# A change to a kernel

A Trainium2 kernel in raw Bass. Each change is traced through the code before it is run; then its result is given, and at the end why.

## The inputs

From the reference program:

~~~python
D_MODEL = 2048
BATCH = 1
SEQ = 256
DEPTH = 2
DEC_BATCH = 1
DEC_SEQ = 64
PAST_LEN = 256
CHUNK = 64
N_A = (DEPTH + 1) // 2
N_C = DEPTH // 2
EPS = 1e-6
RET_HEADS = 8
RET_DK = 128
RET_DV = 128
RET_WIDTH = RET_HEADS * RET_DV
POOL_WINDOWS = (2, 4, 8, 16)
POOL_GROUPS = 4
POOL_WIDTH = D_MODEL // 2
POOL_GROUP_DIM = POOL_WIDTH // POOL_GROUPS
POOL_BUF = max(POOL_WINDOWS) - 1
IN_A = 2 * RET_HEADS * RET_DK + 2 * RET_WIDTH + POOL_WIDTH
ML_HEADS = 8
ML_DK = 128
ML_DV = 256
ML_QK = ML_HEADS * ML_DK
ML_V = ML_HEADS * ML_DV
ML_CONV = 4
IN_C = 2 * ML_QK + 2 * ML_V + 2 * ML_HEADS
D_FF = 5632
FFN_CONV = 3
kernel_name = 'streaming_retention_pool_mlstm_convffn'
_drawn_inputs = setup_inputs
def setup_inputs(seed: int = 0) -> dict:
    key = jax.random.key(seed)
    ks = iter(jax.random.split(key, 40))
    nrm = lambda shape, scale: scale * jax.random.normal(next(ks), shape, jnp.float32)
    return {
        'x_prompt': nrm((BATCH, SEQ, D_MODEL), 1.0),
        'x_sample': nrm((DEC_BATCH, DEC_SEQ, D_MODEL), 1.0),
        'state_ret': nrm((N_A, DEC_BATCH, RET_HEADS, RET_DK, RET_DV), 0.3),
        'cache_pool': nrm((N_A, DEC_BATCH, POOL_BUF, POOL_WIDTH), 1.0),
        'state_mlstm_C': nrm((N_C, DEC_BATCH, ML_HEADS, ML_DK, ML_DV), 0.3),
        'state_mlstm_n': nrm((N_C, DEC_BATCH, ML_HEADS, ML_DK), 0.3),
        'state_mlstm_m': nrm((N_C, DEC_BATCH, ML_HEADS), 1.0),
        'cache_mlstm_conv': nrm((N_C, DEC_BATCH, ML_CONV - 1, 2 * ML_QK), 1.0),
        'cache_ffn_conv': nrm((DEPTH, DEC_BATCH, FFN_CONV - 1, D_FF), 1.0),
        'norm_mix': 1.0 + nrm((DEPTH, D_MODEL), 0.02),
        'norm_ffn': 1.0 + nrm((DEPTH, D_MODEL), 0.02),
        'norm_final': 1.0 + nrm((D_MODEL,), 0.02),
        'w_in_a': nrm((N_A, D_MODEL, IN_A), D_MODEL ** -0.5),
        'w_pool': nrm((N_A, POOL_GROUPS, POOL_GROUP_DIM, POOL_GROUP_DIM), POOL_GROUP_DIM ** -0.5),
        'pool_scale': 1.0 + nrm((N_A, POOL_WIDTH), 0.1),
        'w_out_a': nrm((N_A, RET_WIDTH + POOL_WIDTH, D_MODEL), (RET_WIDTH + POOL_WIDTH) ** -0.5),
        'w_in_c': nrm((N_C, D_MODEL, IN_C), D_MODEL ** -0.5),
        'conv_c_w': nrm((N_C, ML_CONV, 2 * ML_QK), 0.5),
        'conv_c_b': nrm((N_C, 2 * ML_QK), 0.01),
        'b_i': nrm((N_C, ML_HEADS), 0.1),
        'b_f': jnp.linspace(3.0, 6.0, ML_HEADS, dtype=jnp.float32)[None, :] + nrm((N_C, ML_HEADS), 0.1),
        'ml_norm': 1.0 + nrm((N_C, ML_V), 0.02),
        'w_out_c': nrm((N_C, ML_V, D_MODEL), ML_V ** -0.5),
        'w_up': nrm((DEPTH, D_MODEL, D_FF), D_MODEL ** -0.5),
        'w_gate': nrm((DEPTH, D_MODEL, D_FF), D_MODEL ** -0.5),
        'ffn_conv_w': nrm((DEPTH, FFN_CONV, D_FF), 0.6),
        'ffn_conv_b': nrm((DEPTH, D_FF), 0.01),
        'w_down': nrm((DEPTH, D_FF, D_MODEL), D_FF ** -0.5),
    }
def setup_inputs(seed=0):
    import zlib
    import numpy as np
    out = dict(_drawn_inputs(seed))
    spreads = {}
    factors = {'norm_final': 2.91, 'ml_norm': 7.11, 'ffn_conv_b': 7.157}
    for name, (base, spread) in spreads.items():
        noise = np.random.default_rng([zlib.crc32(name.encode()), seed]).standard_normal(out[name].shape)
        drawn = base * np.exp(spread * noise) if base else spread * noise
        out[name] = __import__('jax').numpy.asarray(drawn.astype(out[name].dtype))
    for name, factor in factors.items():
        out[name] = (out[name] * factor).astype(out[name].dtype)
    return out
~~~

## The kernel

This version passes the check below. Parts that the changes do not touch are left out, as marked.

~~~python
from contextlib import ExitStack, contextmanager
import numpy as np
import concourse.bass as bass
from concourse import mybir
F32 = mybir.dt.float32
F32R = mybir.dt.float32r
ALU = mybir.AluOpType
ACT = mybir.ActivationFunctionType
P = 128
D_MODEL, SEQ, DEC_SEQ, PAST_LEN = 2048, 256, 64, 256
T = SEQ + DEC_SEQ
HEADS, DK = 8, 128
RET_DV, ML_DV = 128, 256
# ... lines 14 to 19 left out
RING = 4
UK, UM = 4, 2
UW = UK * UM * P
WIDE_LO = 512 - T
FIRST = 2 * UM * P
AHEAD = RING - 1
U_HEADS = 0
U_POOL = U_HEADS + HEADS * 8
U_OUTA = U_POOL + POOL_GROUPS * 4
U_FFN0 = U_OUTA + KT // UM * 4
FFN_UNITS = FT // UM * 8 + KT // UM * FT // UK
U_ML = U_FFN0 + FFN_UNITS
U_GATES = U_ML + 4
GATE_UNITS = 2
U_OUTC = U_ML + GATE_UNITS + HEADS * 12
U_FFN1 = U_OUTC + KT // UM * 4
UNITS = U_FFN1 + FFN_UNITS
# ... lines 37 to 49 left out
        self.at, self.width = {}, 0
    def add(self, name, width):
        self.at[name] = (self.width, width)
# ... lines 53 to 67 left out
class Count:
    def __init__(self, sem):
        self.sem, self.base, self.n, self.i, self.per = sem, 0, 0, None, 0
    def inc(self, ins):
        ins.then_inc(self.sem, 1)
        self.n += 1
    def value(self):
        known = self.base + self.n
        return known if self.i is None else self.i * self.per + known
# ... lines 77 to 88 left out
class Unit:
    def __init__(self, first, i=None, per=0):
        assert per % RING == 0
        self.first, self.i, self.per = first, i, per
        self.slot = first % RING
    def plus(self, k):
        return Unit(self.first + k, self.i, self.per)
    def number(self, add=0):
        return self.first + add if self.i is None else self.i * self.per + (self.first + add)
    def turn(self, scale, add):
        known = self.first // RING * scale + add
        return known if self.i is None else self.i * (self.per // RING * scale) + known
    @property
    def exists(self):
        return self.first < UNITS
def trunk_kernel(nc, x_in, weights, w_pool_in, cols_in, consts_in, ret_tables_in, ret_state_in, ml_state_in,
                 y_out, ret_out, pool_out, c_out, m_out, conv_out, ffn_out, m_scratch):
    with ExitStack() as ctx:
        def sb(name, width, dt=F32, parts=P):
            return ctx.enter_context(nc.sbuf_tensor(name, [parts, width], dt))
        def sem(name):
            return ctx.enter_context(nc.semaphore(name))
# ... lines 111 to 113 left out
        w_hi, w_lo = sb("w_hi", RING * UW, F32R), sb("w_lo", RING * UW, F32R)
# ... lines 115 to 117 left out
        sq_sum, sq_one = sb("sq_sum", T), sb("sq_one", T)
# ... lines 119 to 137 left out
        first_sq = work[:, heads_only + 6 * T:heads_only + 6 * T + 16 * T]
# ... lines 139 to 155 left out
        QE = 3 + SEQ + 3 + DEC_SEQ
        QW = QE - 3
        TP = 3 * P
        QP = SEQ + 3 + P
        VW = ML_DV + 1
        qk_ext = piece(2 * QE, restart=True)
        qk_pad, qk_tanh = piece(2 * QP), piece(2 * QW)
        qk = qk_pad.rearrange("p (m t) -> p m t", m=2)[:, :, 0:QW]
        conv_rows = piece(16 * 2 * 3)
        g_rows, g_pair, g_tok = piece(TP), piece(TP), piece(TP)
# ... lines 166 to 171 left out
        iw_b, q_iw = piece(DEC_SEQ), piece(P)
        kw_tok = piece(TP)
        vm_pad, vm_tok = piece(2 * TP), piece(3 * VW)
# ... lines 175 to 189 left out
        def first_part(k):
            return slice(k * FIRST, (k + 1) * FIRST)
# ... lines 192 to 202 left out
        mk_blocks = blocks_kv[:, 0:TP].rearrange("p (n s a) -> p n s a", n=3, s=4)
        mv_blocks = blocks_kv.rearrange("p (e n s a) -> p e n s a", e=2, n=3, s=4)
        h_blocks = num_sq.rearrange("p (n e f a) -> p e n f a", n=3, e=2, f=4)
        k_rows = kw_tok.rearrange("p (n c) -> p n c", n=3)
        v_rows = vm_tok.rearrange("p (n c) -> p n c", n=3)[:, :, 0:ML_DV].rearrange("p n (e c) -> p e n c", e=2)
# ... lines 208 to 212 left out
        def two(ap, width=T):
            return ap.rearrange("p (m t) -> p m t", m=2)
# ... lines 215 to 218 left out
        def high(ap, t):
            return ap[:, bass.ds(t * 2 * T, T)]
        def low(ap, t):
            return ap[:, bass.ds(t * 2 * T + T, T)]
        def highs(ap, t):
            return two(ap[:, bass.ds(t * 2 * T, 4 * T)], 2 * T)[:, :, 0:T]
        def lows(ap, t):
            return two(ap[:, bass.ds(t * 2 * T, 4 * T)], 2 * T)[:, :, T:2 * T]
# ... lines 227 to 233 left out
        gb = ctx.enter_context(nc.psum_tensor("gb", [P, 4, 512], F32))
        ab = ctx.enter_context(nc.psum_tensor("ab", [P, 4, 512], F32))
        rt_halves = ab[:, 3, 0:HALF], ab[:, 2, 0:HALF]
        def bank(b, m):
            return gb[:, 2 * b + m, 0:T]
        def banks(b):
            return gb[:, 2 * b:2 * b + 2, 0:T]
        def lows_of(b):
            return gb[:, 2 * b:2 * b + 2, T:T + WIDE_LO]
        left_bank = ab[:, 1, :].rearrange("p (u c) -> p u c", u=2)
        def both(ap):
            return ap.unsqueeze(1).to_broadcast([P, 2, T])
        def sems(text):
            return [sem(name) for name in text.split()]
# ... lines 248 to 253 stand in the diff
            "mix_loaded cols_loaded con_loaded w_pool_loaded ret_table_loaded ret_s0_loaded c_loaded")
        ret_stored, c_stored, y_stored, rows_stored = sems("ret_stored c_stored y_stored rows_stored")
        hi_ready, lo_ready, unit_used, pair_taken = sems("hi_ready lo_ready unit_used pair_taken")
        a_hi_ready, a_ready, sq_done, pool_step = sems("a_hi_ready a_ready sq_done pool_step")
        norm_sum, norm_std, rt_ready = sems("norm_sum norm_std rt_ready")
        first_squares, first_sum, last_added, last_squares, z_ready, rt_half = sems(
            "first_squares first_sum last_added last_squares z_ready rt_half")
        dve_step, = sems("dve_step")
        qk_raw, qk_ready, ret_intra, v_tok_ready, ret_state, mix_ready = sems(
            "qk_raw qk_ready ret_intra v_tok_ready ret_state mix_ready")
        ret_scores, ret_summed, ret_sq_sum = sems("ret_scores ret_summed ret_sq_sum")
        v_turned, v_tok_act, k_turned, k_tok_ready, k_tok_act, gate_ready = sems(
            "v_turned v_tok_act k_turned k_tok_ready k_tok_act gate_ready")
        gate_tanh, ret_sq, ret_std, mix_hi = sems("gate_tanh ret_sq ret_std mix_hi")
        b_ready, = sems("b_ready")
        pooled_ready, pool_summed, pool_hi = sems("pooled_ready pool_summed pool_hi")
        conv_ready, up_ready, f_ready, gelu_ready, up_hi = sems("conv_ready up_ready f_ready gelu_ready up_hi")
        gates_dve, gates_act, gates_turned, gates_tok = sems(
            "gates_dve gates_act gates_turned gates_tok")
        rows_in_dram, m_loaded = sems("rows_in_dram m_loaded")
        qk_conv, qk_tanh_ready, qk_silu, late_ready, iw_ready, dw_ready, ml_intra, vm_tok_ready = sems(
            "qk_conv qk_tanh_ready qk_silu late_ready iw_ready dw_ready ml_intra vm_tok_ready")
        mk_turned, mk_tok_ready, mk_tok_act, vm_tok_act, h_placed, h_placed_act = sems(
            "mk_turned mk_tok_ready mk_tok_act vm_tok_act h_placed h_placed_act")
        ml_scores, vm_turned, ml_summed, num_sq_ready, ml_state, ml_var, ml_std, ml_rs = sems(
            "ml_scores vm_turned ml_summed num_sq_ready ml_state ml_var ml_std ml_rs")
        h_ready, h_turned, o_tanh_ready, ml_y, ml_y_hi, ml_b_ready = sems(
            "h_ready h_turned o_tanh_ready ml_y ml_y_hi ml_b_ready")
        y_ready, y_ready_pool, rt_copied, last_half = sems(
            "y_ready y_ready_pool rt_copied last_half")
        gate_scaled, left_summed, left_turned, left_placed, left_added, squares_before = sems(
            "gate_scaled left_summed left_turned left_placed left_added squares_before")
        def ffn_blocks(unit0, pair0):
            out, f = [], 0
            for k in BLOCKS:
                down_unit, down_pair = unit0 + 4 * k, pair0 + k
                out.append((f, k, unit0, pair0, down_unit, down_pair))
                unit0, pair0, f = down_unit + KT // UM * (k // UK), down_pair + KT // UM, f + k
# ... lines 292 to 294 left out
        def _(sp):
            def load(u):
                if u.i is not None or u.first >= RING:
                    sp.wait_ge(lo_ready, u.number(1 - RING))
                sp.dma_start(raw[:, u.slot * UW:(u.slot + 1) * UW],
                             weights[bass.ds(u.number(), 1)].rearrange("o p n -> p (o n)"))\
                    .then_inc(raw_loaded[u.slot], 16)
# ... lines 302 to 310 left out
            def load_first(k):
                sp.dma_start(raw[:, first_part(k)], weights[k // 2][:, (k % 2) * FIRST:(k % 2 + 1) * FIRST])\
# ... lines 313 to 356 left out
            def load_m(h):
                sp.dma_start(m_b, m_scratch[bass.ds(h, 1)].to_broadcast([P, TP])).then_inc(m_loaded, 16)
            def ml_load(h, j, i=None):
                load(Unit(U_ML + GATE_UNITS + 12 + j) if i is None else Unit(U_ML + GATE_UNITS + 24 + j, i, 12))
                if j == 2 and i is None:
                    sp.wait_ge(gates_dve, 3)
                    sp.wait_ge(gates_act, 4)
                    sp.dma_start(m_scratch, g_rows[0:HEADS, :]).then_inc(rows_in_dram, 16)
# ... lines 365 to 403 left out
        def _(pool):
            step = Count(pool_step)
            def add_square(t, sem_, at):
                pool.wait_ge(pool_step, step.value())
                pool.wait_ge(sem_, at)
                pool.wait_ge(cols_loaded, 16)
                step.inc(nc.gpsimd.tensor_tensor(sq_one[:], tile(x, t), tile(x, t), ALU.mult))
                pool.wait_ge(pool_step, step.value())
                step.inc(nc.gpsimd.tensor_tensor(sq_sum[:], sq_sum[:], sq_one[:], ALU.add))
            def squares(norm, pair, pairs=KT // 2):
                if norm > 1:
                    pool.wait_ge(norm_sum, norm)
                step.inc(nc.gpsimd.memset(sq_sum[:], 0.0))
                with counted(pool, pairs, [(step, 4)]) as i:
                    for m in range(2):
# ... lines 419 to 426 stand in the diff
            pool.wait_ge(rt_half, 1)
            for first, last in ((0, 4), (4, 10)):
                y = y_piece(z, 0, first, last).rearrange("p (k t) -> p k t", k=last - first)
                nc.gpsimd.tensor_tensor(y, y, rt[:, 0:HALF].unsqueeze(1).to_broadcast([P, last - first, HALF]),
                                        ALU.mult).then_inc(y_ready_pool, 1)
        @block.tensor
        def _(pe):
            def unit(u, kg, groups, act, b, taken=None, outs=UM):
                pe.wait_ge(lo_ready, u.number(1))
                if kg == 0 and taken is not None:
                    pe.wait_ge(pair_taken, taken)
                for m in range(outs):
                    for k in range(UK):
                        at = u.slot * UW + (k * outs + m) * P
                        hi, lo = high(act, kg * UK + k), low(act, kg * UK + k)
                        for n, (w, v) in enumerate(((w_hi, hi), (w_hi, lo), (w_lo, hi))):
                            last = nc.tensor.matmul(bank(b, m), w[:, at:at + P], v,
                                                    start=kg == k == n == 0,
                                                    stop=kg == groups - 1 and k == UK - 1 and n == 2)
                last.then_inc(unit_used, 1)
            def left_of(u, q, quads, act, out):
                for k in range(UK):
                    t = (q * UK + k) * 2 * T + T + WIDE_LO
                    w = w_hi[:, u.slot * UW:(u.slot + 2) * UW].rearrange("p (u k c) -> p u k c", u=2, k=UK)
                    last = nc.tensor.matmul(out, act[:, t:t + P], w[:, :, k, :], start=q == k == 0,
                                            stop=q == quads - 1 and k == UK - 1)
                return last
            def wide_quad(u, q, quads, act, taken, group, apart=0, fresh=None, out=left_bank):
                final, low_first = q == quads - 1, q % 2 == 1
                if q == 0:
                    if fresh is not None:
                        pe.wait_ge(fresh[0], fresh[1] + fresh[2])
                    pe.wait_ge(hi_ready, u.number(2))
                    pe.wait_ge(left_turned, group)
                    left_of(u, 0, quads, act, out)
                def next_left():
# ... lines 463 to 466 left out
                    pe.wait_ge(hi_ready, u.number(4))
# ... lines 468 to 470 left out
                def high_weights(p, ms=range(UM)):
                    if q == 0:
                        pe.wait_ge(pair_taken, taken + p)
                    for m in ms:
                        for k in range(UK):
                            at, t = u.plus(p).slot * UW + (k * UM + m) * P, (q * UK + k) * 2 * T
                            last = nc.tensor.matmul(gb[:, 2 * p + m, :], w_hi[:, at:at + P], act[:, t:t + 512],
                                                    start=q == k == 0, stop=final and low_first and k == UK - 1)
                    if low_first:
                        last.then_inc(unit_used, 1)
                def low_weights(p, ms=range(UM)):
                    pe.wait_ge(lo_ready, u.number(p + 1))
                    for m in ms:
                        for k in range(UK):
# ... lines 485 to 487 left out
                    if not low_first:
                        last.then_inc(unit_used if UM - 1 in ms else last_half, 1)
# ... lines 490 to 510 left out
            def first_norm():
                pe.wait_ge(con_loaded, 16)
                pe.wait_ge(first_sum, 1)
                small(ab[:, 0, 0:T], ones, first_sq[:, 0:T]).then_inc(norm_sum, 1)
            def norm(k):
                pe.wait_ge(sq_done, k)
                small(ab[:, 0, 0:T], ones, sq_sum[:]).then_inc(norm_sum, 1)
# ... lines 518 to 556 left out
            def head(h, i):
                for j in range(8):
                    q, kg = divmod(j, 4)
                    unit(Unit(16 + j, i, 8), kg, 4, a, q, i * 2 + (q + 3))
# ... lines 561 to 567 left out
            def first_units():
                for k in range(UK):
                    hi, lo, at = high(a, k), low(a, k), first_part(k).start
# ... lines 571 to 573 left out
                    else:
                        pe.wait_ge(a_ready, k // 2 + 1)
                        pe.wait_ge(hi_ready, k // 2 + 1)
                    for m in range(2 * UM):
                        for n, v in enumerate((hi, lo)):
                            nc.tensor.matmul(gb[:, m, 0:T], w_hi[:, at + m * P:at + (m + 1) * P], v,
                                             start=k == n == 0, stop=False)
                    if k % 2 == 0:
                        pe.wait_ge(first_w, k // 2 + 1)
                    else:
                        pe.wait_ge(lo_ready, k // 2 + 1)
                    for m in range(2 * UM):
                        last = nc.tensor.matmul(gb[:, m, 0:T], w_lo[:, at + m * P:at + (m + 1) * P], hi,
# ... lines 587 to 598 stand in the diff
                if j == 0:
                    first_norm()
                if j == 2:
                    ret_scores_of(0)
                if j == 4:
                    ret_sums(0)
# ... lines 605 to 611 left out
            for p in range(POOL_GROUPS):
                for kg in range(4):
                    j = 4 * p + kg
                    unit(Unit(U_POOL + j), kg, 4, a, p % 2, PR_POOL + p - 1)
# ... lines 616 to 628 left out
            def ffn(unit0, pair0, k_norm, a_base, f_base, group, last=False):
                for n, (f, k, u0, p0, down_u, down_p) in enumerate(ffn_blocks(unit0, pair0)):
                    done = 0
                    if n == 0:
                        for q in range(4):
                            wide_quad(Unit(u0 + 2 * q), q, 4, a, p0 - 1, group, fresh=(a_ready, a_base, 2))
# ... lines 635 to 642 left out
                    quads = k // UK
# ... lines 644 to 657 left out
            def gate_unit(g):
                u = Unit(U_GATES + g)
                pe.wait_ge(lo_ready, u.number(1))
# ... lines 661 to 666 left out
                last.then_inc(unit_used, 1)
# ... lines 668 to 672 left out
            def ml_scores_of(h):
# ... lines 674 to 678 left out
                small(ab[:, 2, TP:4 * P], k[:, s:s + P], q[:, s:s + P]).then_inc(ml_scores, 1)
            def ml_sums(h):
# ... lines 681 to 694 left out
                small(ab[:, 1, VW:2 * VW - P], k2, v2[:, P:VW]).then_inc(ml_summed, 1)
            for j in range(4):
                pe.wait_ge(a_ready, 16 + 2 * j + 2)
# ... lines 698 to 702 left out
            for j in range(8):
                q, kg = divmod(j, 4)
# ... lines 705 to 709 left out
            def ml_head(h, j, u, b):
                q, kg = divmod(j, 4)
# ... lines 712 to 740 left out
        def _(act):
            def split(u):
                if not u.exists:
                    return
                act.wait_ge(raw_loaded[u.slot], u.turn(16, 16))
                if u.i is not None or u.first >= RING:
                    act.wait_ge(unit_used, u.number(1 - RING))
                at = u.slot * UW
                nc.scalar.activation(w_hi[:, at:at + UW], raw[:, at:at + UW], ACT.Copy).then_inc(hi_ready, 1)
# ... lines 750 to 783 left out
            def ret_mix(h):
                act.wait_ge(mix_ready, h + 1)
                act.wait_ge(cols_loaded, 16)
                nc.scalar.activation(high(b, h), mix, ACT.Copy).then_inc(mix_hi, 1)
# ... lines 788 to 803 left out
            def first_upper(k):
# ... lines 805 to 809 left out
                nc.scalar.activation(w_hi[:, at], raw[:, at], ACT.Copy).then_inc(hi_ready if k % 2 else first_w_hi, 1)
# ... lines 811 to 813 left out
            for q in range(4):
# ... lines 815 to 822 left out
                nc.scalar.activation(first_sq[:, q * 4 * T:(q + 1) * 4 * T], x[:, q * 4 * T:(q + 1) * 4 * T],
                                     ACT.Square).then_inc(first_squares, 1)
# ... lines 825 to 885 left out
            def ffn_upper(g, t):
                act.wait_ge(up_ready, g + 1)
                act.wait_ge(cols_loaded, 16)
                nc.scalar.activation(highs(b, t), two(up), ACT.Copy).then_inc(up_hi, 1)
# ... lines 890 to 895 left out
            def ffn(unit0, pair0, k_norm, g0, weight, next_weight, group):
# ... lines 897 to 949 left out
                else:
                    act.wait_ge(pair_taken, down_p + KT // UM - 1)
                    z_of(KT // UM - 2)
            ffn(U_FFN0, PR_FFN0, 1, 0, "ffn0", "mix1", OUT_GROUPS)
            H8 = slice(0, HEADS)
            def gates(j):
                if j == 0:
                    act.wait_ge(gates_dve, 1)
                    nc.scalar.activation(g_u[H8, :], g_e[H8, :], ACT.Exp, scale=-1.0).then_inc(gates_act, 1)
                if j == 1:
                    act.wait_ge(gates_dve, 2)
                    nc.scalar.activation(g_l[H8, :], g_b[H8, :], ACT.Ln).then_inc(gates_act, 1)
                if j == 2:
                    act.wait_ge(gates_dve, 3)
                    nc.scalar.activation(g_pair[64:64 + HEADS, 0:T], g_e[H8, :], ACT.Exp, scale=-1.0)
                    nc.scalar.activation(g_rows[H8, T:T + 1], cols[H8, COL["m0"]:COL["m0"] + 1], ACT.Exp,
                                         bias=g_m[H8, 3:4]).then_inc(gates_act, 1)
                    nc.scalar.activation(g_pair[32:32 + HEADS, 0:SEQ], g_pair[H8, 0:SEQ], ACT.Exp,
                                         bias=g_m[H8, 2:3])
                    nc.scalar.activation(g_pair[32:32 + HEADS, SEQ:T], g_pair[H8, SEQ:T], ACT.Exp,
                                         bias=g_m[H8, 3:4]).then_inc(gates_act, 1)
            def qk_tanh_of(h):
                act.wait_ge(qk_conv, h + 1)
                nc.scalar.activation(two(qk_tanh, QW), qk, ACT.Tanh, scale=0.5).then_inc(qk_tanh_ready, 1)
# ... lines 974 to 999 left out
            def ml_squares(h):
                act.wait_ge(ml_summed, h + 1)
                nc.scalar.activation(blocks(num_sq, ML_DV), ab[:, 0:3, 0:ML_DV], ACT.Square).then_inc(num_sq_ready, 1)
# ... lines 1003 to 1096 left out
        def _(dve):
            step = Count(dve_step)
            V = nc.vector
            def own():
                dve.wait_ge(dve_step, step.value())
            def split(u):
                if not u.exists:
                    return
                dve.wait_ge(hi_ready, u.number(1))
                at = u.slot * UW
                if u.i is None and U_GATES <= u.first < U_GATES + GATE_UNITS:
                    r, w = (v[:, at:at + UW].rearrange("p (k c) -> p k c", k=2 * UK)[:, :, P // 2:P] for v in (raw, w_hi))
                    V.tensor_tensor(w, r, w.bitcast(F32), ALU.subtract).then_inc(lo_ready, 1)
                    return
                V.tensor_tensor(w_lo[:, at:at + UW], raw[:, at:at + UW], w_hi[:, at:at + UW].bitcast(F32),
                                ALU.subtract).then_inc(lo_ready, 1)
            def a_lower(p, weight, ready):
# ... lines 1114 to 1118 left out
                last.then_inc(a_ready, 1)
# ... lines 1120 to 1123 left out
            def used(u_last):
                dve.wait_ge(unit_used, u_last)
# ... lines 1126 to 1141 left out
            def add_wide_to_x(p, b, units, taken):
# ... lines 1143 to 1146 left out
                V.tensor_tensor(two(tiles(x, p * 2))[:, :, 0:WIDE_LO], lows_of(b),
                                two(tiles(x, p * 2))[:, :, 0:WIDE_LO], ALU.add).then_inc(pair_taken, 1)
# ... lines 1149 to 1227 left out
            def pool_steps(j, units, then=None):
                used(units)
                if j:
                    dve.wait_ge(pool_summed, j)
                taken, b = PR_POOL + j + 1, j % 2
                j = POOL_GROUPS - 1 - j
                ext, dst, other = two(pool_ext, EXT), two(pool_a, EXT), two(pool_b, EXT)
                s0 = POOL_BUF + SEQ + POOL_BUF
                src = banks(b)
                V.tensor_copy(ext[:, :, POOL_BUF + SEQ:s0],
                              cols[:, COL["pool_hist"] + 2 * j * POOL_BUF:COL["pool_hist"] + 2 * (j + 1) * POOL_BUF]
                              .rearrange("p (m t) -> p m t", m=2))
                V.tensor_tensor(ext[:, :, POOL_BUF:POOL_BUF + SEQ], src[:, :, 0:SEQ], both(rt[:])[:, :, 0:SEQ],
                                ALU.mult)
                V.tensor_tensor(ext[:, :, s0:EXT], src[:, :, SEQ:T], both(rt[:])[:, :, SEQ:T], ALU.mult)\
                    .then_inc(pair_taken, 1)
                dve.wait_ge(pair_taken, taken)
                if then:
                    then()
                rows = pool_rows[:, 4 * j * POOL_BUF:4 * (j + 1) * POOL_BUF]\
                    .rearrange("p (m g t) -> p m g t", m=2, g=2)
                V.tensor_copy(rows[:, :, 0, :], ext[:, :, SEQ:SEQ + POOL_BUF])
                V.tensor_copy(rows[:, :, 1, :], ext[:, :, EXT - POOL_BUF:EXT])
                src, width = ext, EXT
                for level in range(j + 1):
                    shift = 1 << level
                    width -= shift
                    step.inc(V.tensor_tensor(dst[:, :, 0:width], src[:, :, shift:shift + width],
                                             src[:, :, 0:width], ALU.add))
                    own()
                    src, dst, other = dst, other, dst
                w = 2 << j
                p0, d0 = POOL_BUF - w + 1, s0 - w + 1
                fix = con[:, CON["pool_fix"] + 16 * j:CON["pool_fix"] + 16 * (j + 1)]
                step.inc(V.tensor_tensor(src[:, :, p0:p0 + 16], src[:, :, p0:p0 + 16],
                                         fix.unsqueeze(1).to_broadcast([P, 2, 16]), ALU.mult))
                own()
                V.scalar_tensor_tensor(two(pooled)[:, :, 0:SEQ], src[:, :, p0:p0 + SEQ], 1.0 / w,
                                       ext[:, :, POOL_BUF:POOL_BUF + SEQ], ALU.mult, ALU.subtract)
                V.scalar_tensor_tensor(two(pooled)[:, :, SEQ:T], src[:, :, d0:d0 + DEC_SEQ], 1.0 / w,
                                       ext[:, :, s0:EXT], ALU.mult, ALU.subtract).then_inc(pooled_ready, 1)
            def pool_lower(j):
                dve.wait_ge(pool_hi, j + 1)
                for m in range(2):
                    t = HEADS + 2 * j + m
                    V.scalar_tensor_tensor(low(b, t), ab[:, 2 + m, 0:T], col("pool_scale", 0, 2 * (POOL_GROUPS - 1 - j) + m),
                                           high(b, t).bitcast(F32), ALU.mult, ALU.subtract).then_inc(b_ready, 1)
            def first_lower(k):
# ... lines 1276 to 1279 left out
                V.scalar_tensor_tensor(low(a, k), tile(x, k), col("mix0", k), high(a, k).bitcast(F32),
                                       ALU.mult, ALU.subtract).then_inc(a_ready if k % 2 else first_a, 1)
                if k % 2:
                    dve.wait_ge(hi_ready, k // 2 + 1)
# ... lines 1284 to 1286 left out
                V.tensor_tensor(w_lo[:, at], raw[:, at], w_hi[:, at].bitcast(F32), ALU.subtract)\
                    .then_inc(lo_ready if k % 2 else first_w, 1)
# ... lines 1289 to 1291 left out
            for q in range(4):
                if q == 0:
                    for k in range(UK):
                        first_lower(k)
                else:
                    a_lower(2 * q, "mix0", 2 * q + 1)
                    split(Unit(2 * q))
# ... lines 1299 to 1315 stand in the diff
                if j == 0:
                    norm(0)
                    V.memset(two(pool_ext, EXT)[:, :, 0:POOL_BUF], 0.0)
                    V.memset(k_tok, 0.0)
                    V.memset(v_tok, 0.0)
                    first_qk_scaled()
                    V.tensor_tensor(cos_r, con[:, CON["cos"]:CON["cos"] + T], rt[:], ALU.mult)
                    step.inc(V.tensor_tensor(sin_r, con[:, CON["sin"]:CON["sin"] + T], rt[:], ALU.mult))
# ... lines 1324 to 1334 left out
                if j == 5:
                    own()
# ... lines 1337 to 1344 left out
            with counted(dve, HEADS - 2, [(step, 3)]) as i:
                for j in range(8):
                    split(Unit(16 + AHEAD + j, i, 8))
                    ret_tail(i + 1, j)
                    if j == 4:
                        ret_qk(i + 2, i * 8 + 20)
                    if j == 5:
                        ret_turn_k(i + 2)
                        ret_place_k(i + 2)
# ... lines 1354 to 1363 stand in the diff
                for j in range(8):
                    if j == 5:
                        turn_left(group, bank)
                        place_rest(group)
                    if j == 7:
# ... lines 1369 to 1392 left out
            def extra_a(j):
                if j == 0:
                    pool_steps(3, U_POOL + 16, lambda: split(Unit(U_OUTA + AHEAD)))
# ... lines 1396 to 1398 left out
            def ffn_gate(layer, t, units):
                own()
                ext = two(g_ext, GE)
# ... lines 1402 to 1407 left out
                V.tensor_tensor(two(low_gate)[:, :, 0:WIDE_LO], lows_of(0), r[:, :, 0:WIDE_LO], ALU.mult)
# ... lines 1409 to 1411 left out
            def ffn_conv(layer, t, g):
                dve.wait_ge(gate_scaled, g + 1)
                ext, conv = two(g_ext, GE), two(g_conv, GW)
                rows = ffn_rows[:, bass.ds(t * 4 + layer * FT * 4, 8)].rearrange("p (m g t) -> p m g t", m=2, g=2)
                for n in range(FFN_CONV):
                    for m in range(2):
# ... lines 1418 to 1421 left out
                        else:
                            if m == 0:
                                own()
                            ins = V.scalar_tensor_tensor(conv[:, m, :], ext[:, m, n:n + GW], w, conv[:, m, :],
# ... lines 1426 to 1431 left out
            def ffn_up(units, group, u):
# ... lines 1433 to 1435 left out
                V.tensor_tensor(two(up), banks(1), r, ALU.mult).then_inc(pair_taken, 1)
# ... lines 1437 to 1444 left out
                lo = two(low_gate)
                V.tensor_tensor(ext[:, :, 2:2 + SEQ], ext[:, :, 2:2 + SEQ], lo[:, :, 0:SEQ], ALU.add)
                V.tensor_tensor(ext[:, :, s0:GE], ext[:, :, s0:GE], lo[:, :, SEQ:T], ALU.add).then_inc(gate_scaled, 1)
# ... lines 1448 to 1455 left out
            def ffn_lower(g, t):
                dve.wait_ge(up_hi, g + 1)
                V.tensor_tensor(lows(b, t), two(up), highs(b, t).bitcast(F32), ALU.subtract).then_inc(f_ready, 1)
# ... lines 1459 to 1553 left out
            H8 = slice(0, HEADS)
            C_S = 0.25 * DK ** -0.5
            ends = slice(SEQ - 1, T, DEC_SEQ)
            def gates(j):
# ... lines 1558 to 1571 left out
                if j == 1:
                    dve.wait_ge(gates_act, 1)
                    V.tensor_scalar(g_b[H8, :], g_u[H8, :], 1.0, None, ALU.add).then_inc(gates_dve, 1)
# ... lines 1575 to 1579 left out
                if j == 2:
# ... lines 1581 to 1601 left out
                    V.tensor_tensor(g_e[H8, :], g_b[H8, :], g_rows[H8, 0:T], ALU.add).then_inc(gates_dve, 1)
                    dve.wait_ge(gates_dve, 3)
                    V.tensor_copy(g_m[H8, 0:2], g_e[H8, ends])
                if j == 3:
                    dve.wait_ge(gates_turned, 1)
                    V.tensor_copy(g_tok, ab[:, 0, 0:TP]).then_inc(gates_tok, 1)
            def ml_qk(h, units, b):
# ... lines 1609 to 1618 left out
                for n in range(ML_CONV):
                    for m in range(2):
# ... lines 1621 to 1624 left out
                        else:
                            if m == 0:
                                own()
                            ins = V.scalar_tensor_tensor(z[:, m, :], ext[:, m, n:n + QW], w, z[:, m, :],
# ... lines 1629 to 1635 left out
            def ml_silu(h):
                dve.wait_ge(qk_conv, h + 1)
                dve.wait_ge(qk_tanh_ready, h + 1)
                V.scalar_tensor_tensor(qk, two(qk_tanh, QW), 1.0, qk, ALU.add, ALU.mult).then_inc(qk_silu, 1)
            def ml_turn_k(h):
# ... lines 1641 to 1643 left out
                V.transpose(blocks_kv[:, SEQ:T], k[:, SEQ + 3:QW]).then_inc(mk_turned, 1)
# ... lines 1645 to 1659 left out
            def ml_weigh(h):
                dve.wait_ge(ml_scores, h + 1)
                dve.wait_ge(mk_tok_ready, h + 1)
                dve.wait_ge(mk_tok_act, h + 1)
                for n in range(3):
                    V.tensor_scalar(kw_tok[:, n * P:(n + 1) * P], kw_tok[:, n * P:(n + 1) * P],
                                    gate_of(n, h, 32), 0.5 * DK ** -0.5, ALU.mult, ALU.mult)
                dve.wait_ge(iw_ready, h + 1)
                V.scalar_tensor_tensor(q_iw[:, 0:DEC_SEQ], qk[:, 0, SEQ + 3:QW], 0.5, iw_b, ALU.mult, ALU.mult)
                dve.wait_ge(dw_ready, h + 1)
                V.scalar_tensor_tensor(sm_t, ab[:, 2, :], C_S, dw, ALU.mult, ALU.mult).then_inc(ml_intra, 1)
            def ml_v(h, units, b, gated):
# ... lines 1672 to 1674 left out
                V.tensor_tensor(two(vm_pad, TP)[:, :, 0:T], banks(b), both(rt[:]), ALU.mult).then_inc(pair_taken, 1)
            def ml_turn_v(h):
                dve.wait_ge(pair_taken, h * 3 + (PR_ML + 2))
                V.transpose(blocks_kv, vm_pad).then_inc(vm_turned, 1)
# ... lines 1679 to 1706 left out
            def ml_var_of(h):
# ... lines 1708 to 1713 left out
                step.inc(V.scalar_tensor_tensor(floor_sq, floor_, EPS, floor_, ALU.mult, ALU.mult))
                step.inc(V.tensor_reduce(m_std, blocks(num_sq, ML_DV), mybir.AxisListType.X, ALU.add))
                own()
                step.inc(V.scalar_tensor_tensor(m_std, m_std, 1.0 / ML_DV, floor_sq, ALU.mult, ALU.add))
                own()
# ... lines 1719 to 1722 left out
            def ml_o(h, units, b):
                used(units)
                V.tensor_tensor(two(o_z), banks(b), both(rt[:]), ALU.mult).then_inc(pair_taken, 1)
            def ml_gate(h):
# ... lines 1727 to 1729 left out
                V.scalar_tensor_tensor(two(o_z), two(o_tanh), 1.0, two(h_t, TP)[:, :, 0:T], ALU.add, ALU.mult)\
                    .then_inc(ml_y, 1)
            def ml_lower(h):
                dve.wait_ge(ml_y, h + 1)
                dve.wait_ge(ml_y_hi, h + 1)
                for m in range(2):
                    last = V.scalar_tensor_tensor(low(b, h * 2 + m), o_z[:, m * T:(m + 1) * T],
                                                  col("ml_norm", h * 2, m), high(b, h * 2 + m).bitcast(F32),
# ... lines 1738 to 1750 left out
            def ml_steps(h, j, first, b):
# ... lines 1752 to 1759 left out
                if j == 7:
                    ml_weigh(h)
# ... lines 1762 to 1766 left out
                if j == 11:
                    ml_states(h, True)
                    ml_var_of(h)
            for j in range(12 + GATE_UNITS):
                if j == 0:
# ... lines 1772 to 1793 stand in the diff
                    ml_turn_k(0)
                if j < 9:
                    gates(j - 6)
                if j == 8:
                    ml_v(0, U_ML + GATE_UNITS + 8, 1, False)
                if j == 9:
                    ml_place_k(0)
                if j == 10:
                    dve.wait_ge(mk_tok_ready, 1)
                    dve.wait_ge(mk_tok_act, 1)
                    ml_turn_v(0)
                if j == 11:
                    ml_place_v(0)
                if j == 12:
# ... lines 1808 to 1817 stand in the diff
                    ml_states(0, False)
                    ml_var_of(0)
                if j == 3:
                    ml_rs_of(0)
                ml_steps(1, j, U_ML + GATE_UNITS + 12, 1)
                if j == 5:
                    ml_turn_h(0)
                if j == 6:
                    ml_place_h(0)
                if j == 7:
# ... lines 1828 to 1842 stand in the diff
                    ml_o(HEADS - 1, U_OUTC, 1)
                    ml_turn_h(HEADS - 1)
                    split(Unit(U_OUTC + AHEAD))
                    ml_place_h(HEADS - 1)
                if j == 1:
                    ml_gate(HEADS - 1)
# ... lines 1849 to 1854 left out
            for m in range(2):
# ... lines 1856 to 1859 left out
                step.inc(V.tensor_tensor(tile(x, KT - 2 + m), bank(1, m), tile(x, KT - 2 + m), ALU.add))
                own()
# ... lines 1862 to 1864 left out
            dve.wait_ge(z_ready, KT // UM)
# ... lines 1866 to 1875 left out
def shape_constants():
# ... lines 1877 to 1882 left out
    def put(name, value, rows=P):
        at, width = CON.at[name]
        con[0:rows, at:at + width] = np.asarray(value).reshape(rows, width)
# ... lines 1886 to 1891 left out
    put("gamma_l", np.tile(np.exp(DEC_SEQ * lg), (P, 1)))
    fix = np.stack([(2 << j) / np.minimum(np.arange(16) + 1, 2 << j) for j in range(POOL_GROUPS)])
    put("pool_fix", np.tile(fix.reshape(1, -1), (P, 1)))
# ... lines 1895 to 1897 left out
    for h in range(HEADS):
        tables[h, :, 0:SEQ] = np.where(t >= s, np.exp(lg[h] * np.maximum(t - s, 0)), 0.0) * DK ** -0.5
        tables[h, :, SEQ:T] = np.exp((np.arange(DEC_SEQ) + 1.0) * lg[h])[None, :]
        ends = np.concatenate([SEQ - 1 - np.arange(SEQ), DEC_SEQ - 1 - np.arange(DEC_SEQ)])
        tables[h, :, T:] = (np.exp(ends * lg[h]) * DK ** -0.5)[None, :]
    return con, tables
def units_of(w):
    k, m = w.shape
    return w.reshape(k // (UK * P), UK, P, m // (UM * P), UM * P).transpose(3, 0, 2, 1, 4).reshape(-1, P, UW)
def kernel(**inputs):
    import concourse.bacc as bacc
    from concourse.bass_utils import run_bass_kernel_spmd
    a = {k: np.asarray(v) for k, v in inputs.items()}
    weights = np.zeros((UNITS, P, UW), np.float32)
    w = a["w_in_a"][0]
# ... lines 1913 to 1919 stand in the diff
    def groups_of(v):
        return units_of(v).reshape(OUT_GROUPS, 2, 4, P, UW).transpose(0, 2, 1, 3, 4).reshape(-1, P, UW)
    weights[U_OUTA:U_FFN0] = groups_of(np.concatenate([w[:HEADS * RET_DV], turned]))
    w = a["w_in_c"][0]
    qk_w = w[:, :2 * HEADS * DK].reshape(D_MODEL, 2, HEADS, DK).transpose(0, 2, 1, 3).reshape(D_MODEL, HEADS, 2 * DK)
    v_w = w[:, 2048:4096].reshape(D_MODEL, HEADS, ML_DV)
    o_w = w[:, 4096:6144].reshape(D_MODEL, HEADS, ML_DV)
    heads_c = units_of(np.stack([qk_w, v_w, o_w], 2).reshape(D_MODEL, -1))
    weights[U_ML:U_GATES] = heads_c[:4]
    weights[U_GATES + GATE_UNITS:U_OUTC] = heads_c[4:]
    g_w = w[:, 6144:].reshape(GATE_UNITS, 2 * UK, P, 2, HEADS).transpose(0, 2, 1, 3, 4)
    gate_units = np.zeros((GATE_UNITS, P, 2 * UK, 4, 32), np.float32)
    gate_units[:, :, :, 0:2, 0:HEADS] = g_w
    gate_units[:, :, :, 2:4, 0:HEADS] = g_w
    weights[U_GATES:U_GATES + GATE_UNITS] = gate_units.reshape(GATE_UNITS, P, UW)
    weights[U_OUTC:U_FFN1] = groups_of(a["w_out_c"][0])
    for layer, at in ((0, U_FFN0), (1, U_FFN1)):
        f = 0
        for k in BLOCKS:
            rows = slice(f * P, (f + k) * P)
            gate, up = (units_of(a[n][layer][:, rows]).reshape(k // 2, 4, P, UW) for n in ("w_gate", "w_up"))
            n = 4 * k
            weights[at:at + n] = np.stack([gate, up], 2).reshape(n, P, UW)
            at += n
            n = KT // UM * (k // UK)
            weights[at:at + n] = units_of(a["w_down"][layer][rows]).reshape(4, 2, k // UK, P, UW)\
                .transpose(0, 2, 1, 3, 4).reshape(n, P, UW)
            at += n
            f += k
    w_pool = a["w_pool"][0].reshape(POOL_GROUPS * 2, P, 2 * P).transpose(1, 0, 2).reshape(P, -1)
    x = np.concatenate([a["x_prompt"][0], a["x_sample"][0]])
    x = x.T.reshape(KT, P, T).transpose(1, 0, 2).reshape(P, -1)
    def features(v):
        v = v.reshape(-1, v.shape[-1])
        return v.T.reshape(-1, P, v.shape[0]).transpose(1, 0, 2)
    def by_head(v):
        return v.reshape(P, 2, HEADS, -1).transpose(0, 2, 1, 3)
    cols = np.zeros((P, COL.width), np.float32)
    def put(name, v, rows=P):
        at, width = COL.at[name]
        cols[0:rows, at:at + width] = v.reshape(rows, width)
# ... lines 1961 to 2007 left out
~~~

## The check

Each version is built for the chip and then run in the instruction-level simulator with its race detector on. The run must end, and the outputs must be finite and agree with the reference within bounds. A version can fail by a data race, a semaphore race, a deadlock, NaN or inf, wrong values, a read of memory that it has not written, or a refusal by the build. The simulator fills memory that was never written with NaN and refuses most reads of bytes that still belong to an earlier tile.

## Change 1, to the kernel above

~~~diff
--- before.py
+++ after.py
@@ -248,6 +248,7 @@
         raw_loaded = [sem(f"raw_loaded{s}") for s in range(RING)]
         x_loaded = [sem(f"x_loaded{n}") for n in range(6)]
         first_raw = [sem(f"first_raw{k}") for k in range(2)]
+        pads_ready, = sems("pads_ready")
         zeros_ready, first_a_hi, first_w_hi, first_a, first_w = sems(
             "zeros_ready first_a_hi first_w_hi first_a first_w")
         mix_loaded, cols_loaded, con_loaded, w_pool_loaded, ret_table_loaded, ret_s0_loaded, c_loaded = sems(
@@ -419,8 +420,40 @@
                         add_square(i * 2 + m, pair_taken, i + (pair + 1))
                 pool.wait_ge(pool_step, step.value())
                 nc.gpsimd.tensor_copy(sq_one[:, 0:1], sq_sum[:, 0:1]).then_inc(sq_done, 1)
+            for n in range(1, 4):
+                pool.wait_ge(first_squares, n + 1)
+                if n > 1:
+                    pool.wait_ge(pool_step, step.value())
+                step.inc(nc.gpsimd.tensor_tensor(first_sq[:, 0:4 * T], first_sq[:, 0:4 * T],
+                                                 first_sq[:, n * 4 * T:(n + 1) * 4 * T], ALU.add))
+            pool.wait_ge(pool_step, step.value())
+            step.inc(nc.gpsimd.tensor_tensor(first_sq[:, 0:2 * T], first_sq[:, 0:2 * T], first_sq[:, 2 * T:4 * T],
+                                             ALU.add))
+            pool.wait_ge(pool_step, step.value())
+            nc.gpsimd.tensor_tensor(first_sq[:, 0:T], first_sq[:, 0:T], first_sq[:, T:2 * T], ALU.add)\
+                .then_inc(first_sum, 1)
             squares(1, PR_OUTA)
             squares(2, PR_ML - KT // 2)
+            pool.wait_ge(pool_step, step.value())
+            step.inc(nc.gpsimd.memset(two(qk_ext, QE)[:, :, 0:3], 0.0))
+            pool.wait_ge(pool_step, step.value())
+            step.inc(nc.gpsimd.memset(qk_pad.rearrange("p (m t) -> p m t", m=2)[:, :, QW:QP], 0.0))
+            pool.wait_ge(pool_step, step.value())
+            step.inc(nc.gpsimd.memset(two(vm_pad, TP)[:, :, T:TP], 0.0))
+            pool.wait_ge(pool_step, step.value())
+            step.inc(nc.gpsimd.memset(q_iw[:, DEC_SEQ:P], 0.0))
+            pool.wait_ge(pool_step, step.value())
+            step.inc(nc.gpsimd.memset(vm_tok.rearrange("p (n t) -> p n t", n=3)[:, :, ML_DV:VW], 1.0))
+            pool.wait_ge(pool_step, step.value())
+            step.inc(nc.gpsimd.memset(kw_tok[:, 2 * P:TP], 0.0))
+            pool.wait_ge(pool_step, step.value())
+            step.inc(nc.gpsimd.memset(vm_tok[:, 2 * VW:2 * VW + ML_DV], 0.0))
+            pool.wait_ge(pool_step, step.value())
+            step.inc(nc.gpsimd.memset(g_pair, 0.0))
+            pool.wait_ge(pool_step, step.value())
+            step.inc(nc.gpsimd.memset(g_rows[0:HEADS, T:TP], 0.0))
+            pool.wait_ge(pool_step, step.value())
+            nc.gpsimd.tensor_copy(sq_one[:, 0:1], sq_sum[:, 0:1]).then_inc(pads_ready, 1)
             squares(3, PR_OUTC)
             squares(4, PR_END - KT // 2, KT // 2 - 2)
             pool.wait_ge(z_ready, KT // UM)
@@ -587,12 +620,29 @@
                                                 start=False, stop=False)
                     if k % 2 == 1:
                         last.then_inc(unit_used, 1)
+            def early_unit(u):
+                pe.wait_ge(a_ready, u + 1)
+                pe.wait_ge(hi_ready, u + 1)
+                at = Unit(u).slot * UW
+                for k in range(2):
+                    hi, lo = high(a, 2 * u + k), low(a, 2 * u + k)
+                    for m in range(2 * UM):
+                        w = w_hi[:, at + k * FIRST + m * P:at + k * FIRST + (m + 1) * P]
+                        nc.tensor.matmul(gb[:, m, 0:T], w, hi, start=False, stop=False)
+                        nc.tensor.matmul(gb[:, m, 0:T], w, lo, start=False, stop=False)
+                pe.wait_ge(lo_ready, u + 1)
+                for k in range(2):
+                    for m in range(2 * UM):
+                        w = w_lo[:, at + k * FIRST + m * P:at + k * FIRST + (m + 1) * P]
+                        last = nc.tensor.matmul(gb[:, m, 0:T], w, high(a, 2 * u + k), start=False, stop=False)
+                last.then_inc(unit_used, 1)
             warm_up()
             first_units()
-            for kg in range(1, 4):
-                pe.wait_ge(a_ready, 2 * kg + 2)
-                unit(Unit(2 * kg), kg, 4, a, 0)
-                unit(Unit(2 * kg + 1), kg, 4, a, 1)
+            for u in range(2, 6):
+                early_unit(u)
+            pe.wait_ge(a_ready, 8)
+            unit(Unit(6), 3, 4, a, 0)
+            unit(Unit(7), 3, 4, a, 1)
             for j in range(8):
                 q, kg = divmod(j, 4)
                 unit(Unit(8 + j), kg, 4, a, q, q + 1)
@@ -1299,17 +1349,9 @@
                     a_lower(2 * q + 1, "mix0", 2 * q + 2)
                     split(Unit(2 * q + 1))
             split(Unit(8))
-            dve.wait_ge(first_squares, 4)
-            w = 8 * T
-            step.inc(V.tensor_tensor(first_sq[:, 0:w], first_sq[:, 0:w], first_sq[:, w:2 * w], ALU.add))
-            own()
-            split(Unit(9))
             dve.wait_ge(con_loaded, 16)
             first_qk()
-            for w in (4 * T, 2 * T):
-                step.inc(V.tensor_tensor(first_sq[:, 0:w], first_sq[:, 0:w], first_sq[:, w:2 * w], ALU.add))
-                own()
-            V.tensor_tensor(first_sq[:, 0:T], first_sq[:, 0:T], first_sq[:, T:2 * T], ALU.add).then_inc(first_sum, 1)
+            split(Unit(9))
             split(Unit(10))
             for j in range(8):
                 split(Unit(8 + AHEAD + j))
@@ -1354,10 +1396,10 @@
                     if j == 7:
                         ret_weigh(i + 2)
             for j in range(16):
+                if j in (4, 8, 12):
+                    pool_steps(j // 4 - 1, U_POOL + j)
                 split(Unit(U_POOL + AHEAD + j))
                 ret_tail(HEADS - 1, j)
-                if j in (4, 8, 12):
-                    pool_steps(j // 4 - 1, U_POOL + j)
                 if j in (9, 13, 15):
                     pool_lower((9, 13, 15).index(j))
             def out_groups(unit0, pair0, weight, a_base, extra, group, bank=1):
@@ -1772,22 +1814,16 @@
                     add_wide_to_x(KT // UM - 1, 1, U_ML, PR_ML)
                     split(Unit(U_ML + AHEAD - 2))
                     split(Unit(U_ML + AHEAD - 1))
+                if j == 13:
+                    ml_weigh(0)
                 split(Unit(U_ML + AHEAD + j))
                 if j == 0:
                     a_lower(KT // UM - 2, "mix1", 23)
                     a_lower(KT // UM - 1, "mix1", 24)
                 if j == 3:
                     norm(2)
-                    V.memset(two(qk_ext, QE)[:, :, 0:3], 0.0)
-                    V.memset(qk_pad.rearrange("p (m t) -> p m t", m=2)[:, :, QW:QP], 0.0)
-                    V.memset(two(vm_pad, TP)[:, :, T:TP], 0.0)
-                    V.memset(q_iw[:, DEC_SEQ:P], 0.0)
-                    V.memset(vm_tok.rearrange("p (n t) -> p n t", n=3)[:, :, ML_DV:VW], 1.0)
-                    V.memset(kw_tok[:, 2 * P:TP], 0.0)
-                    V.memset(vm_tok[:, 2 * VW:2 * VW + ML_DV], 0.0)
-                    V.memset(g_pair, 0.0)
-                    V.memset(g_rows[H8, T:TP], 0.0)
                 if j == 4:
+                    dve.wait_ge(pads_ready, 1)
                     ml_qk(0, U_ML + 4, 0)
                 if j == 5:
                     ml_silu(0)
@@ -1808,10 +1844,7 @@
                     gates(3)
                     dve.wait_ge(gates_tok, 1)
                     ml_late(0)
-                if j == 13:
-                    ml_weigh(0)
             for j in range(12):
-                split(Unit(U_ML + AHEAD + GATE_UNITS + 12 + j))
                 if j == 0:
                     ml_o(0, U_ML + GATE_UNITS + 12, 0)
                 if j == 2:
@@ -1828,15 +1861,16 @@
                     ml_gate(0)
                 if j == 10:
                     ml_lower(0)
+                split(Unit(U_ML + AHEAD + GATE_UNITS + 12 + j))
             with counted(dve, HEADS // 2 - 1, [(step, 16)]) as i:
                 for d in range(2):
                     first = i * 24 + (U_ML + GATE_UNITS + 24 + 12 * d)
                     for j in range(12):
-                        split(Unit(U_ML + AHEAD + GATE_UNITS + 24 + 12 * d + j, i, 24))
                         if j == 0:
                             ml_o(i * 2 + (1 + d), first, 1 - d)
                         ml_steps(i * 2 + (2 + d), j, first, d)
                         ml_tail(i * 2 + (1 + d), j)
+                        split(Unit(U_ML + AHEAD + GATE_UNITS + 24 + 12 * d + j, i, 24))
             def extra_c(j):
                 if j == 0:
                     ml_rs_of(HEADS - 1)
@@ -1913,7 +1947,9 @@
     parts = w[:, :4 * HEADS * DK].reshape(D_MODEL, 4, HEADS, DK).transpose(0, 2, 1, 3).reshape(D_MODEL, -1)
     weights[U_HEADS:U_POOL] = units_of(parts)
     weights[0:8] = weights[0:8].reshape(2, 4, P, UW).transpose(1, 0, 2, 3).reshape(8, P, UW)
-    weights[0:2] = weights[0:2].reshape(2, P, UK, UM * P).transpose(1, 2, 0, 3).reshape(P, 2, UW).transpose(1, 0, 2)
+    for u in (0, 2, 4):
+        weights[u:u + 2] = weights[u:u + 2].reshape(2, P, UK, UM * P).transpose(1, 2, 0, 3)\
+            .reshape(P, 2, UW).transpose(1, 0, 2)
     weights[U_POOL:U_OUTA] = units_of(w[:, 4 * HEADS * DK:]).reshape(POOL_GROUPS, 4, P, UW)[::-1].reshape(-1, P, UW)
     w = a["w_out_a"][0]
     turned = w[HEADS * RET_DV:].reshape(POOL_GROUPS, -1, D_MODEL)[::-1].reshape(-1, D_MODEL)
~~~

### Trace

1. Hunks in order.
- New semaphore `pads_ready`.
- Pool gains the first-norm sum tree over `first_sq`, plus nine memsets of ML buffers and a copy that raises `pads_ready`.
- PE gains `early_unit` for units 2 to 5, on banks `gb[:, 0..3]`.
- DVE loses its tree over `first_sq`; `split(Unit(9))` moves after `first_qk()`.
- `pool_steps` at j = 4, 8, 12 moves ahead of that trip's `split`.
- `ml_weigh(0)` moves ahead of the split at j = 13; nine DVE memsets go; a wait on `pads_ready` comes in at j = 4.
- The splits of both later ML loops move to the end of each trip.
- Host packing covers unit pairs 0, 2 and 4.

2. Does the packing match `early_unit`? The host turns units u, u+1 from (q, P, UK, 256) into (P, UK, q, 256), cut into two units of 1024 columns. Unit 2 then holds global k = 4, 5 and unit 3 holds 6, 7. Each k spans 512 columns (`FIRST` = 2*2*128), ordered q, then m. `early_unit(2)` reads `at + k * FIRST + m * P` with tile 2*2+k = 4, 5, and m = 0..3 goes to `gb[:, m]`, which is `bank(q, m)` = 2q+m. Unit 5 is k = 10, 11. Units 6 and 7 keep the old layout and use `unit(..., 3, 4, a, 0/1)`: k = 12..15, `start` false, `stop` true at the end. Each k meets each bank once, with hi·hi, hi·lo and lo·hi.

3. Do the waits in `early_unit` cover its reads? `first_lower` raises `a_ready` on odd k, giving 2. `a_lower(2*q, ...)` then follows pair by pair, so value 3 means tiles 4, 5, exactly what u = 2 asks (`u + 1`); u = 5 asks 6, tiles 10, 11. `hi_ready` and `lo_ready` stand at 2 after units 0 and 1, and each split adds one, so `u + 1` is the right value for both. The low part of `a` is taken from the high part, so `a_ready` covers both. Unit 6 waits for 8, all tiles. `unit_used` still rises once per unit: `act.wait_ge(unit_used, u.number(1 - RING))` for unit 6 asks 3, raised by unit 2. Slot reuse holds.

4. PSUM flags: the first matmul into each of the four banks has `start=k == n == 0` in `first_units`, and all later ones are false. The Trainium skill's PSUM page says matmuls without the first flag then accumulate where the bit is set; every element of 0:T was set. No other group opens in those banks in between.

5. Pool tree. n = 1 waits `first_squares` 2, n = 2 waits 3, n = 3 waits 4. ScalarE finishes its squares in queue order, so each quarter read is complete, and later squares write other quarters. Every dependent add follows a wait on `step.value()`: 1, 2, 3, then 4 before the final add. The sum is 4T, 2T, T, all in place on SBUF with two SBUF inputs, legal for GpSimd. The final add raises `first_sum`, which `first_norm` awaits. The last add is not counted, but the next Pool instruction touches `sq_sum`, a separate tensor.

6. Can DVE now overwrite `first_sq` under Pool? Formerly `first_qk()` ran after the 8T add, with [8T:16T] already dead; now all 16T may be live. Where `first_qk` writes is left out. `first_sq` begins 6T beyond `heads_only`, and the old order still kept [0:8T] live across `first_qk`. The memsets of `k_tok` and `v_tok`, which might overlap it, come after `norm(0)`, which follows `first_sum` through PE. No printed line shows an overlap.

7. Does `split(Unit(9))` after `first_qk()` lock up? `first_qk` waits for units 0 to 6, all split before. PE unit 8 asks `pair_taken` 1 and `lo_ready` 9, already available or raised here. `first_norm` follows unit 8 and asks Pool and `con_loaded`. No cycle appears.

8. Moved `pool_steps`. At j = 4, `used(U_POOL + 4)`; the old preceding split of U_POOL+7 already needed `hi_ready`, which ScalarE gives only after `unit_used` reaches U_POOL+4. So the PE progress required is equal, and `ret_tail(7, 4)` was already behind that point. At j = 8 the wait `pool_summed` 1 must be met with units up to U_POOL+10 split, one fewer than before. Where PE issues that sum is left out. Group 0's `pooled_ready` comes at j = 4, so PE has units 4 to 10 in which to place it. `ext` reuse still follows `pool_summed`.

9. Pad memsets. Could they hit FFN data still in use? `squares(2, PR_ML - KT // 2)` ends with `pair_taken` at PR_ML (i = 7), raised by `add_wide_to_x(KT // UM - 1, 1, U_ML, PR_ML)`, DVE's last FFN0 step; its matmuls and all earlier DVE work lie behind it. From there to j = 4 the printed DVE code touches weights, `a` and the norm. The first DVE use, `ml_qk(0, ...)`, is behind `dve.wait_ge(pads_ready, 1)`. ScalarE `gates` waits on `gates_dve`, and `m_scratch` DMA waits `gates_dve` 3, both later than that. The nine targets match the removed list, partitions included. Each memset is counted and awaited before the next, and the last copy raises `pads_ready` after all.

10. That copy reads `sq_sum` column 0, and `squares(3, ...)` then memsets `sq_sum` behind `norm_sum` 3 only, which may already be met. This is a later write after an earlier read on one engine. The GPSIMD page's hazard is a read of partitions that a different core wrote just before; here each core stays on its own 16 partitions, in its own order. `sq_one` is rewritten only after a `pool_step` wait on that later memset. Pool waits for nothing that needs `pads_ready`, so no circle.

11. Moved ML splits. At trip j, DVE now has units up to first+j+2 split, against first+j+3. `ml_o` asks `used(first)`, and `ml_steps` at j = 7 asks the scores of its head. A ScalarE step behind its own split of first+j+3 needs unit first+j-1 used, which is split. `ml_weigh(0)` at j = 13 has units up to U_ML+15 available; the head-0 PE loop ends with unit U_ML+13. Middle trips (d = 1) use the same offsets plus 12. The exact PE positions are left out, but a lockup would need PE to issue a result three units late.

12. Weighing. Packing, counts and accumulation close in full. The riskiest new access is Pool's memset of the shared work area, closed by `pair_taken` at PR_ML before it and `dve.wait_ge(pads_ready, 1)` after it. Residual doubt: a race between Pool's tree and `first_qk`, then a lockup from one less unit of lead. The forecast is a pass.

Verdict before the run: it passes the check (chance of passing: 85 in 100).

### Result

The version failed with a data race.

~~~text
RaceCondition: Single-core race (core 0)
WRITE(sq_sum) without proper synchronization with prior op READ(sq_sum) which is Pool instruction #88, but this WRITE is only synchronized with Pool instructions through #87.
Prior Instruction I-779 :  PL TensorCopy wait:S[pool_step]>=79 out=[dt.float32@sq_one_set:[[320, 128], [1, 1]]] in=[dt.float32@sq_sum_set:[[320, 128], [1, 1]]]  update:S[pads_ready]++1
Current Instruction I-781 :  PL Memset wait:S[norm_sum]>=3 out=[dt.float32@sq_sum_set:[[320, 128], [1, 320]]] mode=Const constant=0  update:S[pool_step]++1
~~~

## Trying a fix

The added copy I-779, Pool instruction #88, reads `sq_sum` and raises only `pads_ready`. Its wait of 79 is 4 for the tree, 33 for each of the first two `squares` calls and 9 memsets. The next Pool instruction, memset I-781 at the head of `squares(3, PR_OUTC)`, waits for `norm_sum` 3 and overwrites `sq_sum`. That `norm_sum` value does not depend on the copy, so the memset is ordered only through #87. Step 10 noticed this pair but excused it by core order, which the check does not count as synchronization. Elsewhere a `squares` copy raises `sq_done`, and `norm` raises `norm_sum` from it, so the next memset is ordered. If the copy stays, the repair must put its completion before the memset. A wait on `pads_ready` does that without altering counts; the uncounted final tree add precedes a memset of another tensor and needs none.

~~~diff
--- before.py
+++ after.py
@@ -455,4 +455,5 @@
             pool.wait_ge(pool_step, step.value())
             nc.gpsimd.tensor_copy(sq_one[:, 0:1], sq_sum[:, 0:1]).then_inc(pads_ready, 1)
+            pool.wait_ge(pads_ready, 1)
             squares(3, PR_OUTC)
             squares(4, PR_END - KT // 2, KT // 2 - 2)
~~~

The wait makes the copy's read of `sq_sum` complete before the memset overwrites it. Pool itself issues that copy earlier, and nothing it waits for needs the third sum, so no circle arises. `pads_ready` still rises once, to 1, and all `pool_step` values stay. The main remaining risk is a fault hidden behind this one, likely in the ML loops whose splits moved to the end of the trip and whose PE positions are left out. Chance of passing: 84 in 100.

The patched version passed the check.

The run confirms that a Pool wait on `pads_ready` before `squares(3, PR_OUTC)` closes the race, and it met no second fault in the rest of the change. It does not test each moved split alone, and the patched version was not run on a chip. The patch cures the fault: it orders the conflicting pair and gives up only Pool's freedom to start the `sq_sum` memset before the copy completes. No hunk is taken back.

## Why change 1 failed

The rule that decides the case is that a write must be synchronised with an earlier read, even when both stand in one Pool queue. It comes from the race message. Before the change, the last copy ahead of this memset was the one in `squares(2, ...)`, and its completion reached the memset through PE.

Likely only the checker objects. Both operands cover 128 partitions, and the GPSIMD page of the Trainium skill has each core start its next instruction after finishing its own share. If so, the patch makes explicit, with a real wait, an order that the chip would keep for this pair anyway. Not run on a chip.

The trace in hindsight. Step 10 went wrong in its conclusion. It closed the pair because "each core stays on its own 16 partitions, in its own order". That argument concerns the chip; the step assumed without checking that the race detector grants the same order to consecutive Pool instructions.

The printed code gave a warning. `add_square` puts `pool.wait_ge(pool_step, step.value())` between Pool's own dependent instructions, and the pad memsets do so even where buffers differ. Followed onward, `pads_ready` leads to DVE, and the `pair_taken` waits in `add_square` by which DVE's progress returns to Pool stand after the memset. Step 10's "Pool waits for nothing that needs `pads_ready`" is therefore false as a general statement, and holds only up to that memset. That is enough to rule out a circle at the copy, yet it also means that no wait protected the copy's read.

Step 12 compounded the error: it listed other residual doubts, a Pool tree race against `first_qk` and a lockup, and omitted this pair. The patched version keeps those two places unchanged and passed the check.

To carry over. When a Pool instruction that reads a buffer is added, check that a wait which can pass only after that instruction has completed, or an explicit drain behind it, stands before Pool next overwrites what it read. This race detector does not accept Pool queue order in its place, even where each core keeps to its own partitions.
